# A change to a kernel

A Trainium2 kernel in raw Bass. Each change is traced through the code before it is run; then its result is given, and at the end why.

## The inputs

From the reference program:

~~~python
D_MODEL = 1024
BATCH = 1
SEQ = 256
DEPTH = 2
CHUNK = 64
Q_BLOCK = 128
EPS = 1e-6
N_A_LAYERS = DEPTH // 2
N_B_LAYERS = DEPTH - N_A_LAYERS
A_HEADS = 6
A_HEAD_DIM = 128
A_WIDTH = A_HEADS * A_HEAD_DIM
CONV_K = 4
B_HEADS = 6
QK_NOPE = 128
QK_ROPE = 64
V_HEAD = 128
Q_LORA = 256
KV_LORA = 256
B_WIDTH = B_HEADS * V_HEAD
ROPE_THETA = 10000.0
N_MEM = 256
MEM_HEADS = 4
MEM_HEAD_DIM = 64
MEM_WIDTH = MEM_HEADS * MEM_HEAD_DIM
D_FF = 2816
MIX_WIDTH = A_WIDTH + MEM_WIDTH
A_IN = 4 * A_WIDTH + 2 * A_HEADS + MEM_WIDTH
B_IN = Q_LORA + MEM_WIDTH
DEPTH_2 = 1
D_MIX = D_MODEL
W_POOL = D_MIX // 4
W_SCONV = D_MIX // 4
W_CONF = D_MIX // 4
W_ATTN = D_MIX // 4
POOL_WINDOWS = (2, 4, 8, 16)
N_POOL_GROUPS = len(POOL_WINDOWS)
POOL_GROUP = W_POOL // N_POOL_GROUPS
SCONV_K = 3
CONF_K = 31
N_HEADS = 4
HEAD_V = W_ATTN // N_HEADS
HEAD_QK = HEAD_V // 2
SPLIT_SIZES = (W_POOL, W_SCONV, W_SCONV, W_SCONV, W_CONF, W_CONF, W_ATTN, W_ATTN, W_ATTN)
D_IN = sum(SPLIT_SIZES)
def setup_inputs(seed=0):
    out = dict(first_inputs(seed))
    for name, value in second_inputs(seed + 1).items():
        if name != "x":
            out[name + "_2"] = value
    return out
def setup_inputs(seed=0):
    import zlib
    import numpy as np
    out = dict(_drawn_inputs(seed))
    spreads = {}
    factors = {'ffn1_norm': 3.597,
     'ffn2_norm': 4.316,
     'mem_norm': 8.0,
     'a_out_norm': 4.748,
     'b_q_norm': 8.0,
     'kv_in_norm': 8.0,
     'kv_lat_norm': 8.0,
     'conf_dw_b_2': 5.305,
     'conf_ln_g_2': 3.932,
     'conf_ln_b_2': 8.0,
     'q_norm_g_2': 4.413,
     'k_norm_g_2': 4.621,
     'lam_q2_2': 2.791,
     'lam_k2_2': 8.0,
     'subln_g_2': 3.512,
     'pool_scale_2': 2.743,
     'norm2_g_2': 3.075}
    for name, (base, spread) in spreads.items():
        noise = np.random.default_rng([zlib.crc32(name.encode()), seed]).standard_normal(out[name].shape)
        drawn = base * np.exp(spread * noise) if base else spread * noise
        out[name] = __import__('jax').numpy.asarray(drawn.astype(out[name].dtype))
    for name, factor in factors.items():
        out[name] = (out[name] * factor).astype(out[name].dtype)
    return out
~~~

## The kernel

This version passes the check below. Parts that the changes do not touch are left out, as marked.

~~~python
import concourse.bass as bass
from concourse import mybir
from contextlib import ExitStack
P = 128
SEQ = 256
TB = SEQ // P
D = 1024
KB = D // P
FF = 2816
CW = 256
STEPS = FF // CW
TILE = KB * CW
RING = 3
EPS = 1e-6
NEG = -1e30
# ... lines 16 to 19 left out
MH = 4
# ... lines 21 to 23 left out
TWO_PI = (6.28125, 0.0019350051879882812, 3.0199159819e-07)
ROUND = 12582912.0
# ... lines 26 to 28 left out
          ("pool_scale", 2), ("sconv", 6), ("conf_w", 62), ("conf_b", 2), ("ln_g", 2), ("ln_b", 2),
          ("q_g", 1), ("k_g", 1), ("subln", 1), ("A_log", 6), ("dt_bias", 6), ("lam", 128), ("pool_w", 256)]
# ... lines 31 to 37 stand in the diff
out_evac ain_evac conv_done silu_done l2_sq l2_sum l2_sd qk_ready
g_exp1 g_dve1 g_act2 beta_ready decay_g_ready gcol_ps rows_ps gcol_sb rows_sb
# ... lines 40 to 48 left out
def columns(table):
    at, where = 0, {}
    for name, width in table:
# ... lines 52 to 62 stand in the diff
ATT = [("mem0", "mem", MH), ("mem1", "mem", MH), ("mla", "mla", BH), ("diff", "diff", MH)]
def program(nc, d, out, stop=99):
# ... lines 65 to 67 left out
    CC, n_con = columns(CONSTS)
    tile0, n_tiles = {}, 0
# ... lines 70 to 83 stand in the diff
        enter = ctx.enter_context
        def sb(name, shape, dt=f32):
            return enter(nc.sbuf_tensor(name, shape, dt))
        S = {n: enter(nc.semaphore(n)) for n in SEMS}
        w_loaded = [S["w_loaded0"], S["w_loaded1"], S["w_loaded2"]]
        RAW = sb("w_raw", [P, RING, TILE])
        WH = sb("w_hi_part", [P, RING, TILE], f32r)
        WL = sb("w_lo_part", [P, RING, TILE], f32r)
        X = sb("x_res", [P, KB, SEQ])
# ... lines 93 to 95 left out
        HH = sb("h_hi_part", [P, 4, SEQ], f32r)
        HL = sb("h_lo_part", [P, 4, SEQ], f32r)
        PAR = sb("params", [P, n_par])
        CON = sb("consts", [P, n_con])
        ZB = sb("zeros_bf", [P, 512], bf16)
        SD = sb("norm_dev", [P, SEQ])
        RS = sb("norm_rs", [P, SEQ])
        KM = [sb(f"mem_k{l}", [P, 2, SEQ]) for l in range(2)]
        VM2 = [sb(f"mem_v{l}", [P, TB, 2 * P]) for l in range(2)]
        QM = sb("mem_q", [P, 2, SEQ])
# ... lines 106 to 111 left out
        PS = enter(nc.psum_tensor("ps", [P, 8, 512], f32))
# ... lines 113 to 115 left out
        def con(name, a=0, n=None):
            lo, hi = CC[name]
            return CON[:, lo + a:(hi if n is None else lo + a + n)]
        def area(at, *dims):
            n = 1
            for x in dims:
                n *= x
            assert at + n <= AR_N, (at, dims)
            v = AR[:, at:at + n]
            if len(dims) == 2:
                v = v.rearrange("p (a b) -> p a b", b=dims[1])
            if len(dims) == 3:
                v = v.rearrange("p (a b c) -> p a b c", b=dims[1], c=dims[2])
            return v
        def bank(b, w=512):
            return PS[:, b, 0:w]
        def pairs(v):
            return v.rearrange("p (a b) -> p a b", b=SEQ)
        def over(v, n):
# ... lines 135 to 141 stand in the diff
        YQKV = area(0, 18, SEQ)
# ... lines 143 to 166 left out
        KR = area(4 * SEQ + 2 * U, SEQ)
        COS = area(5 * SEQ + 2 * U, SEQ)
        SIN = area(6 * SEQ + 2 * U, SEQ)
        LATE = 7 * SEQ + 2 * U
        LAT = area(LATE, 2, SEQ)
        LSQ = area(LATE + 2 * SEQ, 2, SEQ)
        QQ = area(LATE + 4 * SEQ, BH, 2, SEQ)
        ROT = area(LATE + 4 * SEQ + 2 * U, BH, SEQ)
        UP = area(0, 2, SEQ + 16)
# ... lines 176 to 179 left out
        SB_, SC_, SH_, CA_, CG_ = (area(2688 + 512 * i, 2, SEQ) for i in range(5))
# ... lines 181 to 183 left out
        ZQ = area(6848, 4, SEQ)
        ZS = area(7872, 4, SEQ)
        ZV = area(8896, TB, 2 * P)
# ... lines 187 to 192 left out
        ATT_AT = {"mem0": 0, "mem1": LATE + 4 * SEQ + 3 * U, "mla": LATE + 4 * SEQ + 3 * U, "diff": 12736}
        def att_work(phase):
            at = ATT_AT[phase]
# ... lines 196 to 206 left out
        POSI = area(LATE + 4 * SEQ, SEQ).bitcast(i32)
# ... lines 208 to 213 stand in the diff
            return 4 + u % 2 if maps == 1 else 6
        def o_bank(maps, g):
            return 6 + g % 2 if maps == 1 else 7
        def stat(k, u, m):
            at = 4 * ADEPTH * k + 4 * (u % ADEPTH) + TB * m
# ... lines 219 to 237 left out
        def matmul3(o, w_hi, w_lo, a_hi, a_lo, start, stop):
            nc.tensor.matmul(o, w_hi, a_hi, start=start, stop=False, skip_group_check=True)
            nc.tensor.matmul(o, w_hi, a_lo, start=False, stop=False, skip_group_check=True)
            return nc.tensor.matmul(o, w_lo, a_hi, start=False, stop=stop, skip_group_check=True)
        def width(n):
            if n == tile0["ain"]:
                return KB * 2 * AH
            if n == tile0["dkv"] + 1:
                return KB * P
            if tile0["ukv"] <= n < tile0["ukv"] + 2 or tile0["uq"] <= n < tile0["uq"] + 2:
# ... lines 248 to 251 left out
            return tile0[name]
        @block.sync
        def _(sp):
            def slot_free(n, more=0):
                if n >= RING:
                    sp.wait_ge(S["w_split"], n - RING + 1 + more)
            def load(n, src, kb, cols):
                if n >= n_tiles: return
                slot_free(n)
                dst = RAW[:, n % RING, 0:kb * cols].rearrange("p (k c) -> p k c", c=cols)
                sp.dma_start(dst, src).then_inc(w_loaded[n % RING], 16)
            def wide(w):
                return w.rearrange("(k p) n -> p k n", p=P)
            def load_columns(n0, w, start, count):
                v = wide(w)
                for t in range(count):
                    load(n0 + t, v[:, :, start + t * CW:start + (t + 1) * CW], KB, CW)
            def load_ffn(name, w_gate, gate_at, w_up, up_at, w_down):
                n0 = tile0[name]
                if n0 >= n_tiles: return
                wg, wu = wide(w_gate), wide(w_up)
                wd = w_down.rearrange("(s j p) n -> s p j n", j=2, p=P)
                load(n0, wg[:, :, gate_at:gate_at + CW], KB, CW)
                load(n0 + 1, wu[:, :, up_at:up_at + CW], KB, CW)
                with nc.sync.Fori(0, (STEPS - 1) // 2) as i:
                    for j in range(2):
                        n = n0 + 2 + 3 * j
                        at = i * (2 * CW) + (j + 1) * CW
                        for k in range(3):
                            m = n + k
                            slot_free(m, i * 6)
                            dst = RAW[:, m % RING, :]
                            if k < 2:
                                src = (wg, wu)[k][:, :, bass.ds(at + (gate_at, up_at)[k], CW)]
                                dst = dst.rearrange("p (k c) -> p k c", c=CW)
                            else:
                                src = wd[bass.ds(i * 2 + j, 1), :, :, :].rearrange("s p j n -> p (s j) n")
# ... lines 289 to 297 stand in the diff
            load_columns(n + 1, w, 0, 12)
            load_columns(n + 13, w, 4 * AH * P + 2 * AH, 1)
            load_columns(tile0["out0"], d["w_out"][0], 0, 4)
            load_ffn("ffn1", d["ffn2_w_gu"][0], 0, d["ffn2_w_gu"][0], FF, d["ffn2_w_down"][0])
            load_columns(tile0["dkv"], d["w_dkv"], 0, 1)
            load(tile0["dkv"] + 1, wide(d["w_dkv"])[:, :, CW:CW + P], KB, P)
            for t in range(2):
                load(tile0["ukv"] + t, wide(d["w_ukv"])[:, :, t * 768:(t + 1) * 768], 2, 768)
            load_ffn("ffn2", d["ffn1_w_gu"][1], 0, d["ffn1_w_gu"][1], FF, d["ffn1_w_down"][1])
            load_columns(tile0["bin"], d["b_w_in"][0], 0, 2)
            for t in range(2):
                load(tile0["uq"] + t, wide(d["b_w_uq"])[:, :, t * 768:(t + 1) * 768], 2, 768)
            load_columns(tile0["out1"], d["w_out"][1], 0, 4)
            load_ffn("ffn3", d["ffn2_w_gu"][1], 0, d["ffn2_w_gu"][1], FF, d["ffn2_w_down"][1])
            for t, part in enumerate(IN2_ORDER):
                load(tile0["in2"] + t, wide(d["w_in_2"][0])[:, :, part * CW:(part + 1) * CW], KB, CW)
            load_columns(tile0["out2"], d["w_out_2"][0], 0, 4)
# ... lines 315 to 321 stand in the diff
        @block.scalar
        def _(act):
            step = [0]
            def link(ins):
                step[0] += 1
                ins.then_inc(S["act_step"], 1)
                act.wait_ge(S["act_step"], step[0])
            def w_hi(n, i=None):
                if n >= n_tiles:
                    return
                turn = 0 if i is None else i * 6
                act.wait_ge(w_loaded[n % RING], 16 * (n // RING + 1) + (0 if i is None else i * 32))
                if n >= RING:
                    act.wait_ge(S["tile_used"], n - RING + 1 + turn)
# ... lines 336 to 342 stand in the diff
                act.wait_ge(S["norm_ms"], norm_no[name] + 1)
                nc.scalar.activation(SD[:, :], bank(7, SEQ), ACT.Sqrt, bias=EPS, scale=1.0 / D).then_inc(S["norm_sd"], 1)
            def norm(name, src=X):
                for p in range(4):
                    square(name, p, src)
                deviation(name)
            def operand_hi(name, deferred=False):
                v = version[name]
                if v:
                    act.wait_ge(S["tile_used"], free_at[name])
                for p in range(4):
                    if deferred:
                        square(name, p)
# ... lines 356 to 362 stand in the diff
                    act.wait_ge(S["g_scaled"], STEPS * f + s + 1 + turn)
                    nc.scalar.activation(SG, SG, ACT.Silu).then_inc(S["sg_ready"], 1)
                def hidden_hi(s, i=None):
                    turn = 0 if i is None else i * 2
                    act.wait_ge(S["h_raw"], STEPS * f + s + 1 + turn)
                    nc.scalar.activation(HH[:, 2 * (s % 2):2 * (s % 2) + 2, :], HF, ACT.Copy).then_inc(S["h_hi"], 1)
                def one(s, i=None):
                    w_hi(n0 + 3 * s + 2, i)
                    gate(s, i)
                    w_hi(n0 + 3 * s + 3, i)
                    hidden_hi(s, i)
                    w_hi(n0 + 3 * s + 4, i)
                w_hi(n0 + 3)
                deviation(name)
                gate(0)
# ... lines 378 to 383 stand in the diff
                for s in range(2 * loops + 1, STEPS):
                    one(s)
                w_hi(n0 + 3 * STEPS + 2)
# ... lines 387 to 389 left out
            def attention(ph):
# ... lines 391 to 394 left out
                for u in range(n + 1):
                    if u < n:
                        for m in range(maps):
# ... lines 398 to 400 left out
                            for q in range(TB):
                                src = PS[:, s_bank(maps, u, m), q * SEQ:(q + 1) * SEQ] if kind == "mem" else sc[u % ADEPTH][m][:, q, :]
                                last = nc.scalar.activation(
                                    sc[u % ADEPTH][m][:, q, :], src, ACT.Exp, bias=NM(u, m, q),
                                    scale=(MEM_SCALE if kind == "mem" else 1.0), accum_out=SUM(u, m, q))
                            last.then_inc(S["att_e"], 1)
                    if u >= 1:
# ... lines 408 to 439 stand in the diff
            act.wait_ge(S["tile_used"], n0 + 1)
            nc.scalar.activation(BA, PS[:, 6, 0:TB * 2 * AH].rearrange("p (a b) -> p a b", a=TB), ACT.Copy).then_inc(S["g_exp1"], 1)
            w_hi(n0 + RING)
# ... lines 443 to 446 left out
            for t in range(9):
                act.wait_ge(S["tile_used"], n0 + t + 2)
                if t == 0:
                    act.wait_ge(S["pads_ready"], 1)
                nc.scalar.activation(CB[:, 2 * t:2 * t + 2, PAD:PAD + SEQ], pairs(bank(t % 4)), ACT.Copy).then_inc(S["ain_evac"], 1)
# ... lines 452 to 454 left out
            for t in range(9, 12):
                act.wait_ge(S["tile_used"], n0 + t + 2)
                nc.scalar.activation(T8[:, 2 * (t - 9):2 * (t - 9) + 2, :], pairs(bank(t % 4)), ACT.Silu).then_inc(S["ain_evac"], 1)
# ... lines 458 to 460 left out
            act.wait_ge(S["tile_used"], n0 + 14)
            nc.scalar.activation(QM[:, :, :], pairs(bank(0)), ACT.Copy).then_inc(S["qm_ready"], 1)
# ... lines 463 to 494 left out
            for s in range(LEVELS):
                for g in range(3):
# ... lines 497 to 499 left out
                    nc.scalar.activation(P1[:, 4 * g:4 * g + 4, :], bank(g).rearrange("p (a b) -> p a b", b=P),
                                         ACT.Copy).then_inc(S["lvl_p1sb"], 1)
# ... lines 502 to 511 left out
            for j in range(3):
                nc.scalar.activation(OB[:, 2 * j:2 * j + 2, :], pairs(bank(j)), ACT.Copy).then_inc(S["o_sb"], 1)
                nc.scalar.activation(OSQ[:, 2 * j:2 * j + 2, :], pairs(bank(j)), ACT.Square).then_inc(S["o_sq"], 1)
# ... lines 515 to 519 left out
            attention("mem0")
# ... lines 521 to 539 stand in the diff
            for t in range(2):
                act.wait_ge(S["tile_used"], n0 + t + 1)
                nc.scalar.activation(KN[:, 3 * t:3 * t + 2, :], pairs(bank(4 * t)), ACT.Copy)
                nc.scalar.activation(KN[:, 3 * t + 2, :], bank(4 * t + 1, SEQ), ACT.Copy)
                for tb in range(TB):
                    last = nc.scalar.activation(VM[:, tb, 3 * t:3 * t + 3, :],
                                                bank(4 * t + 2 + tb, 3 * P).rearrange("p (a b) -> p a b", b=P), ACT.Copy)
                last.then_inc(S["ukv_evac"], 1)
# ... lines 548 to 561 stand in the diff
            for t in range(2):
                act.wait_ge(S["tile_used"], n0 + t + 1)
                nc.scalar.activation(QQ[:, 3 * t:3 * t + 3, :, :].rearrange("p a b c -> p a (b c)"),
                                     PS[:, 3 * t:3 * t + 3, :], ACT.Copy).then_inc(S["uq_evac"], 1)
# ... lines 566 to 578 left out
            dst = [CA_, CG_, UP[:, :, 16:16 + SEQ], SB_, SC_, SH_, ZQ[:, 0:2, :], ZQ[:, 2:4, :], ZV]
            act.wait_ge(S["pads_ready"], 2)
            for t in range(9):
                act.wait_ge(S["tile_used"], n0 + t + 1)
                nc.scalar.activation(dst[t], pairs(bank(t % 4)), ACT.Sigmoid if t == 1 else ACT.Copy).then_inc(S["in2_evac"], 1)
# ... lines 584 to 611 left out
        def _(dve):
            step = [0]
            def link(ins):
                step[0] += 1
                ins.then_inc(S["dve_step"], 1)
                dve.wait_ge(S["dve_step"], step[0])
            def poke(sem, n):
                link(nc.vector.memset(SMALL[:, 127:128], 0.0))
                nc.vector.memset(SMALL[:, 127:128], 0.0).then_inc(sem, n)
            def w_lo(n, i=None):
                if n >= n_tiles:
                    return
                dve.wait_ge(S["w_hi"], n + 1 + (0 if i is None else i * 6))
                w = width(n)
                nc.vector.tensor_tensor(WL[:, n % RING, 0:w], RAW[:, n % RING, 0:w], WH[:, n % RING, 0:w],
                                        ALU.subtract).then_inc(S["w_split"], 1)
            def operand_lo(name, p):
                dve.wait_ge(S["hi_ready"], 4 * version[name] + p + 1)
                nc.vector.tensor_tensor(XL[:, 2 * p:2 * p + 2, :], T8[:, 2 * p:2 * p + 2, :],
                                        XH[:, 2 * p:2 * p + 2, :], ALU.subtract).then_inc(S["act_ready"], 1)
# ... lines 632 to 641 stand in the diff
                            out=(X if name == "final" else T8)[:, b, :], in0=src[:, b, :],
                            scalar=par(NORM_GAIN[k], b, 1), in1=RS[:, :], op0=ALU.mult, op1=ALU.mult)
                    if name == "final":
# ... lines 645 to 655 stand in the diff
                def used(n, i):
                    dve.wait_ge(S["tile_used"], n + 1 + (0 if i is None else i * 6))
                def gate(s, n, i=None):
# ... lines 659 to 661 left out
                    nc.vector.tensor_tensor(SG, pairs(bank(4)), over(RS[:, :], 2), ALU.mult).then_inc(S["g_scaled"], 1)
                def up(s, n, i=None):
# ... lines 664 to 666 left out
                    nc.vector.tensor_tensor(HF, pairs(bank(5)), over(RS[:, :], 2), ALU.mult).then_inc(S["glu_free"], 1)
# ... lines 668 to 670 left out
                def hidden_lo(s, i=None):
                    count("h_hi", s, i)
                    half = slice(2 * (s % 2), 2 * (s % 2) + 2)
                    nc.vector.tensor_tensor(HL[:, half, :], HF, HH[:, half, :], ALU.subtract).then_inc(S["h_ready"], 1)
# ... lines 675 to 682 left out
                dve.wait_ge(S["norm_sd"], norm_no[name] + 1)
# ... lines 684 to 689 left out
                with nc.vector.Fori(0, loops) as i:
                    one(1, i)
                    one(2, i)
# ... lines 693 to 700 stand in the diff
                for p in range(4):
                    add_ffn(name, p)
            def add_linear(name, t):
                dve.wait_ge(S["tile_used"], tile0[name] + t + 1)
# ... lines 705 to 724 stand in the diff
                maps = 2 if kind == "diff" else 1
# ... lines 726 to 766 left out
                        evac(u // per - 1)
                evac(n // per - 1)
# ... lines 769 to 775 stand in the diff
                last.then_inc(S["lat_f"], 1)
# ... lines 777 to 794 stand in the diff
            nc.vector.memset(CB[:, :, 0:PAD], 0.0).then_inc(S["pads_ready"], 1)
            for t in range(9):
                w_lo(n0 + t + 1 + RING)
# ... lines 798 to 914 left out
            attention("mem0")
# ... lines 916 to 941 stand in the diff
            nc.vector.tensor_tensor(ROT[:, 0, :], SIN, bank(2, SEQ), ALU.mult)
            link(nc.vector.tensor_tensor(KR, KR, COS, ALU.mult))
            link(nc.vector.tensor_tensor(KR, KR, ROT[:, 0, :], ALU.add))
            nc.vector.tensor_scalar(KR, KR, con("half"), None, ALU.mult).then_inc(S["rope_done"], 1)
            n0 = tile0["ukv"]
            for t in range(2):
# ... lines 948 to 959 stand in the diff
                w_lo(n0 + t + RING)
# ... lines 961 to 965 left out
            nc.vector.tensor_tensor(q, q, ROT, ALU.add).then_inc(S["rope_done"], 1)
# ... lines 967 to 1060 left out
        def _(pe):
            def f32mm(o, w, a, start=True, stop=True):
                return nc.tensor.matmul(o, w, a, start=start, stop=stop, skip_group_check=True)
            def norm(name):
                k = norm_no[name]
                for p in range(4):
                    pe.wait_ge(S["norm_sq"], 4 * k + p + 1)
                    for b in (2 * p, 2 * p + 1):
                        last = f32mm(bank(7, SEQ), con("ones"), SQ[:, b, :], b == 0, b == KB - 1)
                last.then_inc(S["norm_ms"], 1)
            def tile_ready(n, i=None):
                pe.wait_ge(S["w_split"], n + 1 + (0 if i is None else i * 6))
            def w_at(n, at):
                s = slice(at, at + P)
                return WH[:, n % RING, s], WL[:, n % RING, s]
# ... lines 1076 to 1078 left out
            def by_feature(n, b, first=None, outs=None, blocks=2, i=None, row=CW):
                tile_ready(n, i)
                for f in range(blocks):
                    o = outs[f] if outs else bank(b)[:, f * SEQ:(f + 1) * SEQ]
                    for kb in range(KB):
                        if f == 0:
                            operand(first, kb)
                        last = matmul3(o, *w_at(n, kb * row + f * P), XH[:, kb, :], XL[:, kb, :], kb == 0, kb == KB - 1)
                return last.then_inc(S["tile_used"], 1)
            def by_token(n, b, cols, first=None):
                tile_ready(n)
                for tb in range(TB):
                    o = bank(b)[:, tb * cols:(tb + 1) * cols]
                    t = slice(tb * P, (tb + 1) * P)
                    for kb in range(KB):
                        if tb == 0:
                            operand(first, kb)
                        s = slice(kb * cols, (kb + 1) * cols)
                        last = matmul3_tok(o, XH[:, kb, t], XL[:, kb, t], WH[:, n % RING, s], WL[:, n % RING, s],
                                           kb == 0, kb == KB - 1)
                return last.then_inc(S["tile_used"], 1)
# ... lines 1100 to 1103 left out
            def ffn(f, name):
                n0 = tile0[name]
                def gate_up(s, first=None, i=None):
                    n = n0 if s == 0 else n0 + 3 * s - 1
                    for k, free in enumerate(("g_scaled", "glu_free")):
                        if f or s or i is not None:
# ... lines 1110 to 1124 stand in the diff
                    nc.tensor.matmul(bank(b), ZB[:, 0:P], ZB[:, :], start=True, stop=False, skip_group_check=True)
                loops = loops_of(name)
# ... lines 1127 to 1129 left out
                        down(s - 1, n0 + 3 * s + 1, i)
# ... lines 1131 to 1136 stand in the diff
                    by_feature(tile0[name] + t, t, name if t == 0 else None)
            def attention(ph):
# ... lines 1139 to 1171 left out
                def values(u):
# ... lines 1173 to 1176 left out
                    for kb in range(TB):
                        if kind == "mla":
                            v, o = VM[:, kb, u, :], bank(o_bank(maps, g), SEQ)
                        else:
                            r = slice(64 * (u % 2), 64 * (u % 2) + 64)
                            src = ZV if kind == "diff" else VM2[0 if ph == "mem0" else 1]
# ... lines 1183 to 1193 left out
            def latent(r):
                pe.wait_ge(S["lat_sq"], r + 1)
# ... lines 1196 to 1213 stand in the diff
            for t in range(12):
# ... lines 1215 to 1220 left out
            pe.wait_ge(S["qm_ready"], 1)
            for j in range(6):
                pe.wait_ge(S["l2_sq"], j + 1)
                f32mm(bank(j), con("ones"), QKS[:, 2 * j:2 * j + 2, :]).then_inc(S["l2_sum"], 1)
# ... lines 1225 to 1310 left out
            for j in range(3):
                pe.wait_ge(S["o_sq"], j + 1)
                f32mm(bank(3 + j), con("ones"), OSQ[:, 2 * j:2 * j + 2, :]).then_inc(S["o_sum"], 1)
            if stop < 4: return
            pe.wait_ge(S["o_sd"], 3)
# ... lines 1316 to 1325 stand in the diff
            f32mm(bank(2, SEQ), con("swap"), KR).then_inc(S["rope_ps"], 1)
            pe.wait_ge(S["lat_ready"], 1)
            pe.wait_ge(S["rope_done"], 1)
            n0 = tile0["ukv"]
            for t in range(2):
                tile_ready(n0 + t)
                for hh in range(3):
# ... lines 1333 to 1335 left out
                    for tb in range(TB):
                        for kb in range(2):
                            q = slice(tb * P, (tb + 1) * P)
                            last = matmul3_tok(PS[:, 4 * t + 2 + tb, hh * P:(hh + 1) * P], HH[:, kb, q], HL[:, kb, q],
                                               *w_at(n0 + t, kb * 768 + hh * 2 * P + P), kb == 0, kb == 1)
# ... lines 1341 to 1350 stand in the diff
            pe.wait_ge(S["lat_ready"], 2)
            n0 = tile0["uq"]
            for t in range(2):
# ... lines 1354 to 1360 left out
                last.then_inc(S["tile_used"], 1)
            pe.wait_ge(S["uq_evac"], 2)
            for j in range(3):
                f32mm(pairs(bank((6 + j) % 8)), con("swap"), QQ[:, 2 * j:2 * j + 2, 1, :]).then_inc(S["uq_ps"], 1)
# ... lines 1365 to 1415 left out
        def _(pool):
            step = [0]
            def link(ins):
                step[0] += 1
                ins.then_inc(S["pool_step"], 1)
                pool.wait_ge(S["pool_step"], step[0])
            if stop < 8: return
            pool.wait_ge(S["tile_used"], tile0["in2"])
# ... lines 1424 to 1428 left out
            for tb in range(TB):
                src = bass.AP(bias_rows, SEQ - 1 - tb * P, [[ROW, P], [2 * SEQ, MH], [1, SEQ]])
# ... lines 1431 to 1443 left out
def layout(a):
# ... lines 1445 to 1457 left out
    params = {
# ... lines 1459 to 1479 left out
    consts = {
# ... lines 1481 to 1484 left out
        "inv_freq": np.tile(inv, 4).reshape(P, 1), "mla_mask": np.where(future, NEG, 0.0).reshape(P, -1),
# ... lines 1486 to 1518 left out
~~~

## The check

Each version is built for the chip and then run in the instruction-level simulator with its race detector on. The run must end, and the outputs must be finite and agree with the reference within bounds. A version can fail by a data race, a semaphore race, a deadlock, NaN or inf, wrong values, a read of memory that it has not written, or a refusal by the build. The simulator fills memory that was never written with NaN and refuses most reads of bytes that still belong to an earlier tile.

## Change 1, to the kernel above

~~~diff
--- before.py
+++ after.py
@@ -31,7 +31,7 @@
 CONSTS = [("ident", 128), ("ones", 128), ("seg32", 128), ("seg64", 128), ("swap", 128), ("tri", 128),
           ("after", 128), ("level", LEVELS * 128), ("half", 1), ("inv_win", 2), ("inv_cnt", 32),
           ("inv_freq", 1), ("mla_mask", 512)]
-SEMS = """inputs_loaded w_loaded0 w_loaded1 w_loaded2 w_hi w_split tile_used
+SEMS = """x_loaded par_loaded con_loaded mem_loaded down_done w_loaded0 w_loaded1 w_loaded2 w_hi w_split tile_used
 x_ready g_scaled h_raw norm_sq norm_ms norm_sd t8_ready hi_ready act_ready zeros_ready pads_ready
 act_step dve_step pool_step pe_step
 mem_evac sg_ready glu_free h_hi h_ready
@@ -52,11 +52,11 @@
         where[name] = (at, at + width)
         at += width
     return where, at
-PHASES = [("mem", 4), ("ffn0", 33), ("ain", 14), ("out0", 4), ("ffn1", 33), ("dkv", 2), ("ukv", 2),
+PHASES = [("ffn0", 33), ("mem", 4), ("ain", 14), ("out0", 4), ("ffn1", 33), ("dkv", 2), ("ukv", 2),
           ("ffn2", 33), ("bin", 2), ("uq", 2), ("out1", 4), ("ffn3", 33), ("in2", 9), ("out2", 4), ("ffn4", 33)]
-VERSIONS = ["mem", "ffn0", "ain", "out0", "ffn1", "dkv", "ffn2", "bin", "out1", "ffn3", "in2", "out2", "ffn4"]
-NORMS = ["mem", "ffn0", "ain", "ffn1", "dkv", "ffn2", "bin", "ffn3", "final", "in2", "ffn4"]
-NORM_GAIN = ["mem_norm", "ffn1_norm0", "mix_norm0", "ffn2_norm0", "kv_in_norm", "ffn1_norm1", "mix_norm1",
+VERSIONS = ["ffn0", "mem", "ain", "out0", "ffn1", "dkv", "ffn2", "bin", "out1", "ffn3", "in2", "out2", "ffn4"]
+NORMS = ["ffn0", "mem", "ain", "ffn1", "dkv", "ffn2", "bin", "ffn3", "final", "in2", "ffn4"]
+NORM_GAIN = ["ffn1_norm0", "mem_norm", "mix_norm0", "ffn2_norm0", "kv_in_norm", "ffn1_norm1", "mix_norm1",
              "ffn2_norm1", "final_norm", "norm1_2", "norm2_2"]
 IN2_ORDER = [4, 5, 0, 1, 2, 3, 6, 7, 8]
 ADEPTH = 3
@@ -70,14 +70,15 @@
     for name, n in PHASES:
         tile0[name] = n_tiles
         n_tiles += n
-    CUT = {0: "ffn0", 1: "ain", 2: "out0", 3: "out0", 4: "dkv", 5: "bin", 6: "ffn3", 7: "in2", 8: "ffn4"}
+    CUT = {0: "mem", 1: "ain", 2: "out0", 3: "out0", 4: "dkv", 5: "bin", 6: "ffn3", 7: "in2", 8: "ffn4"}
     if stop in CUT: n_tiles = tile0[CUT[stop]]
     version = {name: v for v, name in enumerate(VERSIONS)}
     norm_no = {name: k for k, name in enumerate(NORMS)}
+    x_no = {name: k for k, name in enumerate(n for n in NORMS if n != "mem")}
     free_at = {}
     ends = {name: tile0[name] + n for name, n in PHASES}
     for before, name in zip(VERSIONS, VERSIONS[1:]):
-        free_at[name] = ends[before]
+        free_at[name] = ends[before] - (2 if before.startswith("ffn") else 0)
     ROW = MH * 2 * SEQ
     bias_rows = nc.dram_tensor("bias_rows", [P * (ROW + 1)], f32, kind="Internal")
     with ExitStack() as ctx:
@@ -135,7 +136,7 @@
             return v.unsqueeze(1).broadcast_to([v.shape[0], n, v.shape[1]])
         U = AH * SEQ
         SQ = area(AR_N - KB * SEQ, KB, SEQ)
-        MEMT = area(0, KB, SEQ)
+        MEMT = area(4 * SEQ, KB, SEQ)
         SG = area(0, 2, SEQ)
         HF = area(2 * SEQ, 2, SEQ)
         PAD = 3
@@ -208,6 +209,7 @@
         ANG, TURN, ANG_S, ANG_C = (area(LATE + 5 * SEQ + k * SEQ, SEQ) for k in range(4))
         PI, PI_IN = 3.141592653589793, 3.1415925
         MEM_SCALE, MLA_SCALE, DIFF_SCALE = 64 ** -0.5, (P + ROPE) ** -0.5, 32 ** -0.5
+        MEM_BANK = (4, 5, 6, 4)
         def s_bank(maps, u, m):
             return maps * (u % ADEPTH) + m
         def t_bank(maps, u):
@@ -289,9 +291,9 @@
                                 dst = dst.rearrange("p (k c) -> p k c", c=D)
                             sp.dma_start(dst, src).then_inc(w_loaded[m % RING], 16)
                 load(n0 + 32, wd[STEPS - 1], 2, D)
+            load_ffn("ffn0", d["ffn1_w_gu"][0], 0, d["ffn1_w_gu"][0], FF, d["ffn1_w_down"][0])
             for l in range(2):
-                load_columns(2 * l, d["w_mem_kv"][l], 0, 2)
-            load_ffn("ffn0", d["ffn1_w_gu"][0], 0, d["ffn1_w_gu"][0], FF, d["ffn1_w_down"][0])
+                load_columns(tile0["mem"] + 2 * l, d["w_mem_kv"][l], 0, 2)
             n = tile0["ain"]
             w = d["a_w_in"][0]
             load(n, wide(w)[:, :, 4 * AH * P:4 * AH * P + 2 * AH], KB, 2 * AH)
@@ -315,7 +317,7 @@
             load_ffn("ffn4", d["w_gate_2"][0], 0, d["w_up_2"][0], 0, d["w_down_2"][0])
             if stop < 9: return
             for p in range(4):
-                sp.wait_ge(S["x_ready"], 4 * len(NORMS) + p + 1)
+                sp.wait_ge(S["x_ready"], 4 * len(x_no) + p + 1)
                 sp.dma_start(out.rearrange("(k p) t -> p k t", p=P)[:, 2 * p:2 * p + 2, :],
                              X[:, 2 * p:2 * p + 2, :]).then_inc(S["out_done"], 16)
             sp.wait_ge(S["out_done"], 64)
@@ -336,7 +338,8 @@
                 w = width(n)
                 nc.scalar.activation(WH[:, n % RING, 0:w], RAW[:, n % RING, 0:w], ACT.Copy).then_inc(S["w_hi"], 1)
             def square(name, p, src=X):
-                act.wait_ge(S["x_ready"], 4 * norm_no[name] + p + 1)
+                if name != "mem":
+                    act.wait_ge(S["x_ready"], 4 * x_no[name] + p + 1)
                 nc.scalar.activation(SQ[:, 2 * p:2 * p + 2, :], src[:, 2 * p:2 * p + 2, :],
                                      ACT.Square).then_inc(S["norm_sq"], 1)
             def deviation(name):
@@ -356,7 +359,7 @@
                     act.wait_ge(S["t8_ready"], 4 * v + p + 1)
                     nc.scalar.activation(XH[:, 2 * p:2 * p + 2, :], T8[:, 2 * p:2 * p + 2, :],
                                          ACT.Copy).then_inc(S["hi_ready"], 1)
-            def ffn(f, name):
+            def ffn(f, name, before=None):
                 n0 = tile0[name]
                 def gate(s, i=None):
                     turn = 0 if i is None else i * 2
@@ -378,6 +381,8 @@
                 hidden_hi(0)
                 w_hi(n0 + 4)
                 loops = loops_of(name)
+                if before:
+                    before()
                 with nc.scalar.Fori(0, loops) as i:
                     one(1, i)
                     one(2, i)
@@ -408,32 +413,39 @@
                         act.wait_ge(S["att_t"], u0 + u)
                         nc.scalar.activation(pt[(u - 1) % 2], pairs(bank(t_bank(maps, u - 1))), ACT.Copy).then_inc(S["att_pt"], 1)
             def latent(r, n):
-                act.wait_ge(S["tile_used"], n + 1)
-                nc.scalar.activation(LAT, pairs(bank(0)), ACT.Copy).then_inc(S["lat_sb"], 1)
-                nc.scalar.activation(LSQ, pairs(bank(0)), ACT.Square).then_inc(S["lat_sq"], 1)
+                act.wait_ge(S["lat_sb"], r + 1)
+                nc.scalar.activation(LSQ, LAT, ACT.Square).then_inc(S["lat_sq"], 1)
             def latent_rest(r):
                 act.wait_ge(S["lat_sum"], r + 1)
                 nc.scalar.activation(SD[:, :], bank(7, SEQ), ACT.Sqrt, bias=EPS, scale=1.0 / (2 * P)).then_inc(S["lat_sd"], 1)
                 act.wait_ge(S["lat_f"], r + 1)
                 nc.scalar.activation(HH[:, 0:2, :], LAT, ACT.Copy).then_inc(S["lat_hi"], 1)
-            act.dma_start(PAR[:, :], d["params"]).then_inc(S["inputs_loaded"], 16)
-            act.dma_start(CON[:, :], d["consts"]).then_inc(S["inputs_loaded"], 16)
-            act.dma_start(MEMT, d["mem"].rearrange("(k p) t -> p k t", p=P)).then_inc(S["inputs_loaded"], 16)
-            act.dma_start(X[:, :, :], d["x"].rearrange("(k p) t -> p k t", p=P)).then_inc(S["inputs_loaded"], 16)
-            for n in range(RING):
-                w_hi(n)
-            norm("mem", MEMT)
+            act.dma_start(X[:, :, :], d["x"].rearrange("(k p) t -> p k t", p=P)).then_inc(S["x_loaded"], 16)
+            act.dma_start(PAR[:, :], d["params"]).then_inc(S["par_loaded"], 16)
+            act.dma_start(CON[:, :], d["consts"]).then_inc(S["con_loaded"], 16)
+            act.dma_start(MEMT, d["mem"].rearrange("(k p) t -> p k t", p=P)).then_inc(S["mem_loaded"], 16)
+            w_hi(0)
+            operand_hi("ffn0", True)
+            w_hi(1)
+            w_hi(2)
+            def mem_squares():
+                act.wait_ge(S["mem_loaded"], 16)
+                for p in range(4):
+                    square("mem", p, MEMT)
+            ffn(0, "ffn0", mem_squares)
+            if stop < 1: return
+            deviation("mem")
             operand_hi("mem")
+            for p in range(4):
+                square("ain", p)
+            n0 = tile0["mem"]
             for t in range(4):
-                act.wait_ge(S["tile_used"], t + 1)
+                act.wait_ge(S["tile_used"], n0 + t + 1)
                 dst = (KM, VM2)[t % 2][t // 2]
-                src = pairs(bank(t))
-                nc.scalar.activation(dst[:, :, :], src, ACT.Copy).then_inc(S["mem_evac"], 1)
-                w_hi(t + RING)
-            operand_hi("ffn0", True)
-            if stop < 1: return
-            ffn(0, "ffn0")
-            norm("ain")
+                nc.scalar.activation(dst[:, :, :], pairs(bank(MEM_BANK[t])), ACT.Copy).then_inc(S["mem_evac"], 1)
+                w_hi(n0 + t + RING)
+                if t == 0:
+                    deviation("ain")
             operand_hi("ain")
             if stop < 2: return
             n0 = tile0["ain"]
@@ -521,19 +533,17 @@
             operand_hi("out0")
             out_linear("out0")
             operand_hi("ffn1", True)
+            act.dma_start(POSI, d["positions"]).then_inc(S["pos_loaded"], 16)
             ffn(1, "ffn1")
-            norm("dkv")
-            operand_hi("dkv")
-            if stop < 5: return
-            act.dma_start(POSI, d["positions"]).then_inc(S["pos_loaded"], 16)
             act.wait_ge(S["rope_ang"], 1)
             nc.scalar.activation(SIN, ANG_S, ACT.Sin).then_inc(S["rope_tab"], 1)
             nc.scalar.activation(COS, ANG_C, ACT.Sin).then_inc(S["rope_tab"], 1)
+            if stop < 5: return
+            operand_hi("dkv", True)
             n0 = tile0["dkv"]
+            deviation("dkv")
+            w_hi(n0 + RING)
             latent(0, n0)
-            w_hi(n0 + RING)
-            act.wait_ge(S["tile_used"], n0 + 2)
-            nc.scalar.activation(KR, bank(1, SEQ), ACT.Copy).then_inc(S["rope_in"], 1)
             w_hi(n0 + 1 + RING)
             latent_rest(0)
             n0 = tile0["ukv"]
@@ -548,14 +558,12 @@
                 w_hi(n0 + t + RING)
             operand_hi("ffn2", True)
             ffn(2, "ffn2")
-            norm("bin")
-            operand_hi("bin")
             if stop < 6: return
+            operand_hi("bin", True)
             n0 = tile0["bin"]
+            deviation("bin")
+            w_hi(n0 + RING)
             latent(1, n0)
-            w_hi(n0 + RING)
-            act.wait_ge(S["tile_used"], n0 + 2)
-            nc.scalar.activation(QM[:, :, :], pairs(bank(1)), ACT.Copy).then_inc(S["qm_ready"], 1)
             w_hi(n0 + 1 + RING)
             latent_rest(1)
             n0 = tile0["uq"]
@@ -632,10 +640,12 @@
             def operand_lo_all(name):
                 for p in range(4):
                     operand_lo(name, p)
-            def norm(name, src=X):
+            def norm(name, src=X, split=True):
                 k = norm_no[name]
                 dve.wait_ge(S["norm_sd"], k + 1)
                 link(nc.vector.reciprocal(RS[:, :], SD[:, :]))
+                if name != "final":
+                    dve.wait_ge(S["act_ready"], 4 * version[name])
                 for p in range(4):
                     for b in (2 * p, 2 * p + 1):
                         last = nc.vector.scalar_tensor_tensor(
@@ -645,11 +655,11 @@
                         last.then_inc(S["x_ready"], 1)
                         continue
                     last.then_inc(S["t8_ready"], 1)
-                    if p:
+                    if p and split:
                         operand_lo(name, p - 1)
-                if name != "final":
+                if name != "final" and split:
                     operand_lo(name, 3)
-            def ffn(f, name):
+            def ffn(f, name, after=None):
                 n0 = tile0[name]
                 def count(sem, s, i, n=1):
                     dve.wait_ge(S[sem], STEPS * f + s + n + (0 if i is None else i * 2))
@@ -693,8 +703,14 @@
                 for s in range(2 * loops + 1, STEPS):
                     one(s)
                 w_lo(n0 + 3 * STEPS + 2)
-                dve.wait_ge(S["tile_used"], n0 + 3 * STEPS)
+                if after:
+                    after()
             def add_ffn(name, p):
+                f = int(name[3:])
+                if p < 3:
+                    dve.wait_ge(S["down_done"], 3 * f + p + 1)
+                else:
+                    dve.wait_ge(S["tile_used"], tile0[name] + 3 * STEPS)
                 nc.vector.scalar_tensor_tensor(out=X[:, 2 * p:2 * p + 2, :], in0=pairs(bank(p)), scalar=ffn_scale(name),
                                                in1=X[:, 2 * p:2 * p + 2, :], op0=ALU.mult, op1=ALU.add).then_inc(S["x_ready"], 1)
             def add_ffn_all(name):
@@ -705,20 +721,31 @@
                 nc.vector.tensor_tensor(X[:, 2 * t:2 * t + 2, :], X[:, 2 * t:2 * t + 2, :], pairs(bank(t)),
                                         ALU.add).then_inc(S["x_ready"], 1)
                 w_lo(tile0[name] + t + RING)
-            def gained(name, add=None):
+            def gained(name, add=None, early=None):
                 k, v = norm_no[name], version[name]
                 for p in range(4):
                     if add:
                         add(p)
+                    if p == 1 and early:
+                        early()
                     if p == 0 and v:
                         dve.wait_ge(S["act_ready"], 4 * v)
-                    dve.wait_ge(S["x_ready"], 4 * k + p + 1)
+                    dve.wait_ge(S["x_ready"], 4 * x_no[name] + p + 1)
                     for b in (2 * p, 2 * p + 1):
                         last = nc.vector.tensor_scalar(T8[:, b, :], X[:, b, :], par(NORM_GAIN[k], b, 1), None, ALU.mult)
                     last.then_inc(S["t8_ready"], 1)
                     if p:
                         operand_lo(name, p - 1)
                 operand_lo(name, 3)
+            def deviations_inverted(name):
+                dve.wait_ge(S["norm_sd"], norm_no[name] + 1)
+                link(nc.vector.reciprocal(RS[:, :], SD[:, :]))
+            def scaled_out(name, t, dst, sem, blocks=2):
+                dve.wait_ge(S["tile_used"], tile0[name] + t + 1)
+                if blocks == 2:
+                    nc.vector.tensor_tensor(dst, pairs(bank(t)), over(RS[:, :], 2), ALU.mult).then_inc(sem, 1)
+                else:
+                    nc.vector.tensor_tensor(dst, bank(t, SEQ), RS[:, :], ALU.mult).then_inc(sem, 1)
             def attention(ph):
                 u0, m0, g0 = att0[ph]
                 kind, n = att_of[ph]
@@ -769,7 +796,6 @@
             def latent(r, gain):
                 dve.wait_ge(S["lat_sd"], r + 1)
                 link(nc.vector.reciprocal(RS[:, :], SD[:, :]))
-                dve.wait_ge(S["lat_sb"], r + 1)
                 for b in range(2):
                     last = nc.vector.scalar_tensor_tensor(out=LAT[:, b, :], in0=LAT[:, b, :], scalar=par(gain, b, 1),
                                                           in1=RS[:, :], op0=ALU.mult, op1=ALU.mult)
@@ -777,18 +803,20 @@
                 dve.wait_ge(S["lat_hi"], r + 1)
                 nc.vector.tensor_tensor(HL[:, 0:2, :], LAT, HH[:, 0:2, :], ALU.subtract).then_inc(S["lat_ready"], 1)
             nc.vector.memset(ZB[:, :], 0.0).then_inc(S["zeros_ready"], 1)
-            dve.wait_ge(S["inputs_loaded"], 64)
-            poke(S["x_ready"], 8)
-            for n in range(RING):
-                w_lo(n)
-            norm("mem", MEMT)
-            for t in range(4):
-                w_lo(t + RING)
-            gained("ffn0")
+            dve.wait_ge(S["x_loaded"], 16)
+            poke(S["x_ready"], 4)
+            dve.wait_ge(S["par_loaded"], 16)
+            gained("ffn0", early=lambda: w_lo(0))
+            w_lo(1)
+            w_lo(2)
+            ffn(0, "ffn0", lambda: norm("mem", MEMT))
             if stop < 1: return
-            ffn(0, "ffn0")
             add_ffn_all("ffn0")
-            norm("ain")
+            w_lo(tile0["mem"] + RING)
+            norm("ain", split=False)
+            for t in range(1, 4):
+                w_lo(tile0["mem"] + t + RING)
+            operand_lo_all("ain")
             if stop < 2: return
             n0 = tile0["ain"]
             w_lo(n0 + RING)
@@ -916,26 +944,31 @@
             poke(S["t8_ready"], 4)
             operand_lo_all("out0")
             gained("ffn1", lambda t: add_linear("out0", t))
-            ffn(1, "ffn1")
-            add_ffn_all("ffn1")
-            norm("dkv")
+            def angles():
+                dve.wait_ge(S["pos_loaded"], 16)
+                link(nc.vector.tensor_copy(ANG, POSI))
+                link(nc.vector.tensor_scalar(ANG, ANG, con("inv_freq"), None, ALU.mult))
+                link(nc.vector.tensor_scalar(TURN, ANG, 1.0 / (2 * PI), ROUND, ALU.mult, ALU.add))
+                link(nc.vector.tensor_scalar(TURN, TURN, -ROUND, None, ALU.add))
+                for part in TWO_PI:
+                    link(nc.vector.scalar_tensor_tensor(out=ANG, in0=TURN, scalar=-part, in1=ANG, op0=ALU.mult, op1=ALU.add))
+                link(nc.vector.tensor_scalar(ANG_S, ANG, PI_IN, -PI_IN, ALU.min, ALU.max))
+                link(nc.vector.tensor_scalar(ANG_C, ANG_S, PI / 2, None, ALU.add))
+                link(nc.vector.tensor_scalar(TURN, ANG_C, PI, -2 * PI, ALU.is_gt, ALU.mult))
+                link(nc.vector.tensor_tensor(ANG_C, ANG_C, TURN, ALU.add))
+                nc.vector.tensor_scalar(ANG_C, ANG_C, PI_IN, -PI_IN, ALU.min, ALU.max).then_inc(S["rope_ang"], 1)
+            ffn(1, "ffn1", angles)
+            if stop < 5:
+                add_ffn_all("ffn1")
+                return
+            gained("dkv", lambda p: add_ffn("ffn1", p))
             poke(S["x_ready"], 4)
-            if stop < 5: return
-            dve.wait_ge(S["pos_loaded"], 16)
-            link(nc.vector.tensor_copy(ANG, POSI))
-            link(nc.vector.tensor_scalar(ANG, ANG, con("inv_freq"), None, ALU.mult))
-            link(nc.vector.tensor_scalar(TURN, ANG, 1.0 / (2 * PI), ROUND, ALU.mult, ALU.add))
-            link(nc.vector.tensor_scalar(TURN, TURN, -ROUND, None, ALU.add))
-            for part in TWO_PI:
-                link(nc.vector.scalar_tensor_tensor(out=ANG, in0=TURN, scalar=-part, in1=ANG, op0=ALU.mult, op1=ALU.add))
-            link(nc.vector.tensor_scalar(ANG_S, ANG, PI_IN, -PI_IN, ALU.min, ALU.max))
-            link(nc.vector.tensor_scalar(ANG_C, ANG_S, PI / 2, None, ALU.add))
-            link(nc.vector.tensor_scalar(TURN, ANG_C, PI, -2 * PI, ALU.is_gt, ALU.mult))
-            link(nc.vector.tensor_tensor(ANG_C, ANG_C, TURN, ALU.add))
-            nc.vector.tensor_scalar(ANG_C, ANG_C, PI_IN, -PI_IN, ALU.min, ALU.max).then_inc(S["rope_ang"], 1)
             n0 = tile0["dkv"]
             w_lo(n0 + RING)
+            deviations_inverted("dkv")
+            scaled_out("dkv", 0, LAT, S["lat_sb"])
             w_lo(n0 + 1 + RING)
+            scaled_out("dkv", 1, KR, S["rope_in"], 1)
             latent(0, "kv_lat_norm")
             dve.wait_ge(S["rope_tab"], 2)
             dve.wait_ge(S["rope_ps"], 1)
@@ -948,12 +981,16 @@
                 w_lo(n0 + t + RING)
             gained("ffn2")
             ffn(2, "ffn2")
-            add_ffn_all("ffn2")
-            norm("bin")
-            if stop < 6: return
+            if stop < 6:
+                add_ffn_all("ffn2")
+                return
+            gained("bin", lambda p: add_ffn("ffn2", p))
             n0 = tile0["bin"]
             w_lo(n0 + RING)
+            deviations_inverted("bin")
+            scaled_out("bin", 0, LAT, S["lat_sb"])
             w_lo(n0 + 1 + RING)
+            scaled_out("bin", 1, QM[:, :, :], S["qm_ready"])
             latent(1, "b_q_norm")
             n0 = tile0["uq"]
             for t in range(2):
@@ -1110,15 +1147,20 @@
                             pe.wait_ge(S[free], STEPS * f + s + (0 if i is None else i * 2))
                         by_feature(n + k, 4 + k, first if k == 0 else None, i=i)
                         if first and k == 0:
+                            if name == "ffn0":
+                                pe.wait_ge(S["con_loaded"], 16)
                             norm(name)
                 def down(s, n, i=None, stop_=False):
                     tile_ready(n, i)
                     pe.wait_ge(S["h_ready"], STEPS * f + s + 1 + (0 if i is None else i * 2))
-                    for j in range(2):
-                        for nb in range(KB):
-                            h = 2 * (s % 2) + j
-                            last = matmul3(PS[:, nb // 2, (nb % 2) * SEQ:(nb % 2 + 1) * SEQ], *w_at(n, j * D + nb * P),
-                                           HH[:, h, :], HL[:, h, :], False, stop_ and j == 1 and nb % 2 == 1)
+                    order = [(j, nb) for nb in range(KB) for j in range(2)] if stop_ else [(j, nb) for j in range(2) for nb in range(KB)]
+                    for j, nb in order:
+                        h = 2 * (s % 2) + j
+                        done = stop_ and j == 1 and nb % 2 == 1
+                        last = matmul3(PS[:, nb // 2, (nb % 2) * SEQ:(nb % 2 + 1) * SEQ], *w_at(n, j * D + nb * P),
+                                       HH[:, h, :], HL[:, h, :], False, done)
+                        if done and nb < KB - 1:
+                            last.then_inc(S["down_done"], 1)
                     last.then_inc(S["tile_used"], 1)
                 gate_up(0, name)
                 for b in range(4):
@@ -1131,6 +1173,8 @@
                 for s in range(2 * loops + 1, STEPS):
                     gate_up(s)
                     down(s - 1, n0 + 3 * s + 1)
+                if name == "ffn0":
+                    norm("mem")
                 down(STEPS - 1, n0 + 3 * STEPS - 1, None, True)
             def out_linear(name):
                 for t in range(4):
@@ -1196,18 +1240,19 @@
                 for b in range(2):
                     last = f32mm(bank(7, SEQ), con("ones"), LSQ[:, b, :], b == 0, b == 1)
                 last.then_inc(S["lat_sum"], 1)
-            pe.wait_ge(S["inputs_loaded"], 64)
-            norm("mem")
-            for t in range(4):
-                if t % 2 == 0:
-                    by_feature(t, t, "mem" if t == 0 else None)
-                else:
-                    by_token(t, t, CW)
-            if stop < 1: return
-            pe.wait_ge(S["mem_evac"], 4)
             pe.wait_ge(S["zeros_ready"], 1)
             ffn(0, "ffn0")
-            norm("ain")
+            if stop < 1: return
+            for t in range(4):
+                if t == 3:
+                    pe.wait_ge(S["mem_evac"], 1)
+                if t % 2 == 0:
+                    by_feature(tile0["mem"] + t, MEM_BANK[t], "mem" if t == 0 else None)
+                else:
+                    by_token(tile0["mem"] + t, MEM_BANK[t], CW)
+                if t == 0:
+                    norm("ain")
+            pe.wait_ge(S["mem_evac"], 4)
             if stop < 2: return
             n0 = tile0["ain"]
             by_token(n0, 6, 2 * AH, "ain")
@@ -1316,10 +1361,10 @@
             attention("mem0")
             out_linear("out0")
             ffn(1, "ffn1")
-            norm("dkv")
             if stop < 5: return
             n0 = tile0["dkv"]
             by_feature(n0, 0, "dkv")
+            norm("dkv")
             by_feature(n0 + 1, 1, blocks=1, row=P)
             latent(0)
             pe.wait_ge(S["rope_in"], 1)
@@ -1341,10 +1386,10 @@
                 last.then_inc(S["tile_used"], 1)
             pe.wait_ge(S["ukv_evac"], 2)
             ffn(2, "ffn2")
-            norm("bin")
             if stop < 6: return
             n0 = tile0["bin"]
             by_feature(n0, 0, "bin")
+            norm("bin")
             by_feature(n0 + 1, 1)
             latent(1)
             pe.wait_ge(S["qm_ready"], 2)
~~~

### Trace

1. The diff, in order.
- SEMS: `inputs_loaded` becomes `x_loaded par_loaded con_loaded mem_loaded`, and `down_done` is added.
- PHASES, VERSIONS, NORMS, NORM_GAIN: ffn0 goes before mem, so `tile0["ffn0"]` = 0, `tile0["mem"]` = 33 and ain stays at 37.
- `x_no` counts norms without mem. `free_at` is two tiles earlier after an ffn.
- MEMT moves to 4*SEQ. MEM_BANK = (4, 5, 6, 4).
- SP: ffn0 loads come first, and the final wait uses `len(x_no)`.
- ACT: `square`, `ffn(before)`, `latent`, input DMAs, mem squares inside ffn0, mem evacuation, and dkv/bin deferred.
- DVE: `norm(split)`, `ffn(after)`, `add_ffn` on `down_done`, `gained(early)`, `scaled_out` into LAT, KR and QM, and `angles` moved.
- PE: wait on `con_loaded`, reordered last `down`, mem after ffn0, norms after the first tile of dkv and bin.

2. x_ready counts. `poke(S["x_ready"], 4)` serves x_no 0 (ffn0). The four adds of ffn0 give 8, and ain waits `4 * x_no + p + 1` = 5..8. ffn1 is 2 (9..12), dkv 3 (13..16), the poke after dkv reaches 20 for ffn2 (x_no 4), bin is 5, and so on. `x_no` has ten names, so the output waits 41..44, met by the last ffn's adds. The counts agree.

3. `free_at` with minus 2. The ffn tiles run: gate 0 at n0, up 0 at n0+1, then for s gate n0+3s-1, up n0+3s, down(s-1) n0+3s+1. For s = 10, up is n0+30, after which tile_used is n0+31 = ends-2. The two remaining downs read HH and HL, not XH or XL. The earlier release is sound.

4. `down` with `stop_`. The order is nb outer and j inner, so bank nb//2 ends at odd nb, j = 1. `done` with nb = 1, 3, 5 gives three `down_done` increments, and nb = 7 gives `tile_used`. `add_ffn` waits `3 * f + p + 1` for p < 3 and tile_used n0+33 for p = 3. DVE then reads bank p while TensorE writes bank p+1 or later, which are different banks. This closes.

5. MEMT, SQ, bank 7. MEMT spans 1024 to 3071 elements; SG is 0 to 511 and HF 512 to 1023, so they are disjoint. Mem squares overwrite SQ after ACT's `deviation(name)`, which waited `norm_ms` for ffn0 (SQ consumed). PE's `norm("mem")` writes bank 7 only after norm_sq 5, which follows the Sqrt read on the in-order ACT queue. Closed.

6. Does the mem section deadlock? ACT ends ffn0 with `w_hi(n0 + 3 * STEPS + 2)`, tile 35, needing tile_used 33, which is down(10); PE's `norm("mem")` before it needs only the early squares. DVE then waits norm_sd 2 from `deviation("mem")`. Mem tile 33 needs w_split 34, already given. ACT's ain squares wait for `add_ffn_all`, which follows `norm("mem")` on DVE. `w_hi(36)` needs tile_used 34, and DVE's `w_lo(36)` precedes `norm("ain")`, whose norm_sd comes after `w_hi(36)` on ACT. PE t = 3 needs w_split 37, given by `w_lo(36)`. No cycle appears.

7. Mem banks. Bank 4 at t = 0 is protected by act_ready of mem, which comes after DVE's last read of bank 4 on its queue, provided the left-out `operand` waits on it. The second use at t = 3 waits `mem_evac` 1. Bank 6 is reused by ain after `pe.wait_ge(S["mem_evac"], 4)`.

8. ffn0 now has n0 = 0. Which code depends on n0 being at least RING? In SP's loop, `n = n0 + 2 + 3 * j`, `m = n + k`, `slot_free(m, i * 6)`, with
`if n >= RING: sp.wait_ge(S["w_split"], n - RING + 1 + more)`.
The test is a Python test on the static m. Previously n0 was 4, so the smallest m was 6. Now j = 0, k = 0 gives m = 2, which is below RING = 3, so no wait is emitted in the loop body at that point, on any trip.

9. By hand:
- Before the loop: tiles 0 and 1 load with no wait, correctly.
- Trip i = 0: tile 2 no wait (correct); m = 3 waits w_split 1; m = 4 waits 2; m = 5 waits 3; m = 6 waits 4; m = 7 waits 5.
- Trip i = 1: m = 2 is really tile 8, going to RAW slot 2. It must wait w_split 6, meaning tile 5 has been split. No wait exists. The strongest earlier wait on SP is w_split 5, which covers tile 4 only. The next, m = 3, waits 7, after tile 8's DMA has been issued.
- Trip i = 4 (the last, 10 // 2 = 5 trips): tile 26 goes out knowing only w_split 23, while tile 23 in the same slot needs w_split 24.

10. Could another order cover it? Tile 5's readers of slot 2 are ACT's `WH ... RAW[:, n % RING, 0:w]` copy and DVE's `w_lo(5)` subtract. `w_hi(5)` waits w_loaded[2] ≥ 32 and tile_used 3; w_lo(5) comes after. w_split 5 is reached when tile 4 is split, which needs only tile_used 2 for `w_hi(4)`. Nothing SP observes follows tile 5's split, nor even tile 5's load. The Trainium skill's DMA page says DMAs on one queue are not ordered in their writes and that only the completion semaphore orders them, so queue position gives nothing.

11. Consequence. Tile 8's DMA writes RAW slot 2 with ACT's and DVE's reads of tile 5 unordered against it, and with tile 5's own DMA write unordered too. In a natural schedule SP issues tile 8 right after tile 7, once tile 4 is split, while tile 5's split still awaits tile_used 3 and the ACT and DVE work. A second effect is that w_loaded[2] then has two DMAs outstanding, so the wait for 32 can be met by mixed increments. The conflicting write begins before the DMA's completion increment, so the memory race is met first. If the overwrite went unseen, tile 5's weights would be wrong.

12. Do other loops suffer? ACT's `one(1, i)` starts `w_hi` at n0+5, above RING, so its `tile_used` wait is emitted. PE's `gate_up` guards with `if f or s or i is not None`. Only SP's k = 0, j = 0 access is affected, in ffn0 alone.

13. `scaled_out` for dkv and bin: RS is inverted under `link`, LAT is signalled by `lat_sb`, and ACT's `latent` squares LAT after it. DVE rewrites LAT in `latent` only after `lat_sd`, which follows the square. `angles` waits `pos_loaded`, and ANG at LATE+5*SEQ onward lies clear of SG and HF. Any remaining overlap rests on left-out lines.

14. Weighing: the reordering is consistent in its counts, but ffn0 at tile 0 drops a ring wait inside a hardware loop. The absence is certain on every schedule from trip 1. The forecast is a data race on RAW slot 2, with the semaphore mixing on w_loaded2 as runner-up.

Verdict before the run: it fails with a data race (chance of passing: 4 in 100).

### Result

The version failed with a data race.

~~~text
RaceCondition: Single-core race (core 0)
WRITE(w_raw) without proper synchronization with prior op READ(w_raw) which is Activation instruction #25, but this WRITE is only synchronized with Activation instructions through #20. The current op is SDMA packets on HWDGE queue of SP (qSPDynamicHW) engines 0,1,2,3,4,5,6,7,8,9,10,11,12,13,14,15 (#8 on engine 0).
Prior Instruction I-555 : ACT Activation wait:S[tile_used]>=R[Activation_tmp_552] out=[dt.float32r@w_hi_part_set+4096:[[6144, 128], [1, 2048]]] in=[dt.float32@w_raw_set+4096:[[6144, 128], [1, 2048]], 0, 1, 0] func=ActivationFunctionType.Copy  update:S[w_hi]++1
Current Instruction I-65 :  SP DMACopy out=[dt.float32@w_raw_set+4096:[[6144, 128], [256, 8], [1, 256]], R64[SP_bcreg0_lo:SP_bcreg0_hi]] in=[dt.float32@in_ffn1_w_gu_set:R[SP_tmp_63][[5632, 128], [720896, 8], [1, 256]], R64[SP_bcreg0_lo:SP_bcreg0_hi]] queue=qSPDynamicHW mode=Copy oob_is_err=True cce_op=AluOpType.bypass single_packet=False ant_dge_precooked=True  update:S[w_loaded2]+=16
~~~

## Trying a fix

Steps 8 to 11 found it: SP's unguarded gate load for `m` = 2 writes `w_raw` at +4096, slot 2, updating `w_loaded2`, while Activation #25 still reads it; SP is synchronized only through #20. `slot_free` must emit its wait whenever a trip offset is passed.

~~~diff
--- before.py
+++ after.py
@@ -255,7 +255,7 @@
         @block.sync
         def _(sp):
-            def slot_free(n, more=0):
-                if n >= RING:
-                    sp.wait_ge(S["w_split"], n - RING + 1 + more)
+            def slot_free(n, more=None):
+                if n >= RING or more is not None:
+                    sp.wait_ge(S["w_split"], n - RING + 1 + (0 if more is None else more))
             def load(n, src, kb, cols):
                 if n >= n_tiles: return
~~~

For `m` = 2 the wait becomes `i * 6`: zero on the first trip, met at once, then 6, 12, 18 and 24, each counting the split of the slot's previous tile. Every other load keeps its count, and the split needs nothing from the load it holds back. The risk left is a second fault in the reordered mem, dkv or bin sections, which the early stop hid. Chance of passing: 77 in 100.

The patched version failed with a data race.

~~~text
RaceCondition: Single-core race (core 0)
WRITE(norm_rs) without proper synchronization with prior op READ(norm_rs) which is DVE instruction #521, but this WRITE is only synchronized with DVE instructions through #519.
Prior Instruction I-2392 : DVE TensorTensor wait:S[tile_used]>=90 out=[dt.float32@arena_set+4096:[[17408, 128], [1, 256]]] in=[dt.float32@ps_set+512:[[4096, 128], [1, 256]], dt.float32@norm_rs_set:[[256, 128], [1, 256]]] op=AluOpType.mult  update:S[rope_in]++1
Current Instruction I-2394 : DVE Reciprocal wait:S[lat_sd]>=1 out=[dt.float32@norm_rs_set:[[256, 128], [1, 256]]] in=[dt.float32@norm_dev_set:[[256, 128], [1, 256]]]  update:S[dve_step]++1
~~~

### A second try, on top of the first

The first fault is gone; a second, which it hid, now shows at dkv. The message names a Reciprocal writing `norm_rs`, the first instruction of `latent`, unordered against DVE #521, the `scaled_out` into `KR` that reads `RS` and raises `rope_in`; it is synchronized only through #519. `latent` waits `lat_sd`, which follows `lat_sq` and `lat_sb`, raised by the earlier `scaled_out` into `LAT`. The change added a later reader of `RS` whose completion that chain does not contain. The bin section repeats the slip: the `scaled_out` into `QM` raises `qm_ready`, then `latent(1, ...)` rewrites `RS`. A repair must make each reciprocal wait for that reader: `rope_in` 1 for r = 0, `qm_ready` 2 for r = 1, where ain's evacuation gave the first count. Placed in `latent`, one line serves both.

~~~diff
--- before.py
+++ after.py
@@ -795,4 +795,5 @@
                 evac(n // per - 1)
             def latent(r, gain):
+                dve.wait_ge(S[("rope_in", "qm_ready")[r]], r + 1)
                 dve.wait_ge(S["lat_sd"], r + 1)
                 link(nc.vector.reciprocal(RS[:, :], SD[:, :]))
~~~

Both waits count increments by instructions already issued ahead of them on DVE, or by ACT in ain, so they cannot close a cycle, and they put the last read of `RS` before the reciprocal. `SD`, `LAT` and `KR` are already rewritten only after chains that contain their readers. The remaining risk is a fault past dkv, likely in left-out lines of the later phases, since the run stopped before them. Chance of passing: 82 in 100.

The patched version passed the check.

The run confirms that the slot wait and the `RS` wait together pass; the patched version was not run on a chip. The slot wait cures the fault that a chip could meet, and the patch keeps the change whole. The `RS` wait orders two instructions of VectorE, whose queue the Trainium skill's page "PSUM — Partial Sum Buffer" calls strict FIFO; the runs show that the check asks for this wait, not that a chip would go wrong without it. The bin wait was not tested alone. ACT's `w_hi` has the same static `n >= RING` guard, harmless while its loop starts at n0+5.

## Why change 1 failed

The deciding rule is from the code: a ring slot may be refilled only after its previous tile is split. Before the change ffn0 began at tile 4, so the smallest static m in SP's loop was 6 and every wait was built. A chip could be harmed too: the Trainium skill's page "Trainium Architecture — The Big Picture" calls unsynchronised concurrent access to the same memory a real hazard, so tile 5's weights could be overwritten before they are split.

The second rule: `RS` may be rewritten only once all its readers are known to be done, and the check wants that order shown by a wait or an explicit drain even within DVE's own queue. Before the change ACT evacuated `LAT`, `KR` and `QM`, and `RS` was last read in `norm`, ahead of the split that `act_ready` counts. TensorE's first tile, and with it the chain to `lat_sd`, came after that.

The trace in hindsight. The forecast of the first run was right, and steps 8 to 10 decided it. The recounts hold: trip 1 needs w_split 6, and trip 4's tile 26 needs 24 while only 23 is known. Step 13 is incomplete, and the second run showed where: it follows LAT but does not ask whether `latent` may rewrite RS while `scaled_out` for KR or QM still reads it. The mixed increments on w_loaded2 that step 11 named go with the same wait in the patched version, since w_split 6 implies that tile 5 has landed. Steps 7 and 13 rested partly on left-out lines, and both said so.

To carry over. When a phase moves to the front of a ring of slots, recheck every Python-time guard such as `if n >= RING` that sits inside a hardware loop: a test that is right for the first trip drops the wait on all later trips. When a buffer gains a later reader, recheck that the chain before its next write contains that reader too.
